# A change to a kernel

A Trainium2 kernel in raw Bass. Each change is traced through the code before it is run; then its result is given, and at the end why.

## The inputs

From the reference program:

~~~python
D_MODEL = 1024
BATCH = 1
SEQ = 256
DEPTH = 2
CTX_LEN = 256
GRID_W = 64
EPS = 1e-6
MLA_HEADS = 4
MLA_Q_RANK = 256
MLA_KV_RANK = 128
MLA_NOPE = 64
MLA_ROPE = 32
MLA_V = 64
ROPE_BASE = 10000.0
Q_BLOCK = 128
NA_HEADS = 4
NA_DIM = 64
NA_KR = 8
NA_KC = 16
ML_HEADS = 4
ML_QK = 64
ML_V = 128
ML_CHUNK = 128
N_EXPERTS = 16
D_EXPERT = 1024
EC_FACTOR = 2
MLA_W = MLA_HEADS * MLA_V
NA_W = NA_HEADS * NA_DIM
ML_W = ML_HEADS * ML_V
IN_SIZES = (MLA_Q_RANK, MLA_KV_RANK, MLA_ROPE,
            NA_W, NA_W, NA_W,
            ML_HEADS * ML_QK, ML_HEADS * ML_QK, ML_W, ML_W, 4 * ML_HEADS,
            3 * D_MODEL)
D_IN = sum(IN_SIZES)
kernel_name = 'hybrid_mla_natten_mlstm_ecmoe_diffusion'
_drawn_inputs = setup_inputs
def setup_inputs(seed: int = 0) -> dict:
    key = jax.random.key(seed)
    ks = iter(jax.random.split(key, 32))
    nrm = lambda shape, scale: jax.random.normal(next(ks), shape, jnp.float32) * scale
    L, D = DEPTH, D_MODEL
    f_bias = jnp.linspace(3.0, 6.0, ML_HEADS)
    gate_base = jnp.concatenate([jnp.zeros(ML_HEADS), f_bias, jnp.zeros(ML_HEADS), f_bias])
    return {
        'x': nrm((BATCH, SEQ, D), 1.0),
        'c': nrm((BATCH, D), 1.0),
        'ctx': nrm((BATCH, CTX_LEN, D), 1.0),
        'c_ctx': nrm((D,), 1.0),
        'w_mod': nrm((L, D, 6 * D), 0.5 * D ** -0.5),
        'b_mod': nrm((L, 6 * D), 0.02),
        'g_pre1': 1.0 + nrm((L, D), 0.02),
        'g_post1': 1.0 + nrm((L, D), 0.02),
        'g_pre2': 1.0 + nrm((L, D), 0.02),
        'g_post2': 1.0 + nrm((L, D), 0.02),
        'w_in': nrm((L, D, D_IN), D ** -0.5),
        'g_q': 1.0 + nrm((L, MLA_Q_RANK), 0.02),
        'g_kv': 1.0 + nrm((L, MLA_KV_RANK), 0.02),
        'w_uq': nrm((L, MLA_Q_RANK, MLA_HEADS, MLA_NOPE + MLA_ROPE), MLA_Q_RANK ** -0.5),
        'w_ukv': nrm((L, MLA_KV_RANK, MLA_HEADS, MLA_NOPE + MLA_V), MLA_KV_RANK ** -0.5),
        'rpb': nrm((L, NA_HEADS, 2 * NA_KR - 1, 2 * NA_KC - 1), 0.1),
        'b_ml_gates': gate_base + nrm((L, 4 * ML_HEADS), 0.1),
        'g_ml': 1.0 + nrm((L, ML_W), 0.02),
        'w_br_mla': nrm((L, MLA_W, D), MLA_W ** -0.5),
        'w_br_na': nrm((L, NA_W, D), NA_W ** -0.5),
        'w_br_ml': nrm((L, ML_W, D), ML_W ** -0.5),
        'w_out': nrm((L, D, D), D ** -0.5),
        'w_router': nrm((L, D, N_EXPERTS), D ** -0.5),
        'w_e1': nrm((L, N_EXPERTS, D, D_EXPERT), D ** -0.5),
        'w_e3': nrm((L, N_EXPERTS, D, D_EXPERT), D ** -0.5),
        'w_e2': nrm((L, N_EXPERTS, D_EXPERT, D), D_EXPERT ** -0.5),
    }
def setup_inputs(seed=0):
    import zlib
    import numpy as np
    out = dict(_drawn_inputs(seed))
    spreads = {}
    factors = {'g_post2': 3.091, 'g_q': 7.716, 'g_kv': 2.715, 'rpb': 5.281}
    for name, (base, spread) in spreads.items():
        noise = np.random.default_rng([zlib.crc32(name.encode()), seed]).standard_normal(out[name].shape)
        drawn = base * np.exp(spread * noise) if base else spread * noise
        out[name] = jnp.asarray(drawn.astype(out[name].dtype))
    for name, factor in factors.items():
        out[name] = (out[name] * factor).astype(out[name].dtype)
    return out
~~~

## The kernel

This version passes the check below. Parts that the changes do not touch are left out, as marked.

~~~python
from contextlib import ExitStack
import numpy as np
import concourse.bass as bass
from concourse import mybir
F32 = mybir.dt.float32
ALU = mybir.AluOpType
ACT = mybir.ActivationFunctionType
AX = mybir.AxisListType
P = 128
D = 1024
KD = D // P
CTX = 256
SEQ = 256
T = CTX + SEQ
EPS = 1e-6
NEG = -1e30
GRID_W = 64
HEADS = 4
# ... lines 19 to 21 left out
QK = NOPE + ROPE
NA_KR, NA_KC = 8, 16
RPB_R, RPB_C = 2 * NA_KR - 1, 2 * NA_KC - 1
ML_V = 128
N_EXP = 16
CAP = 32
GROUP = P // CAP
SLOTS = 8
# ... lines 30 to 44 left out
class Layer:
    def __init__(self, n):
        self.n = n
        self.streams = [0, 1] if n == 0 else [1]
# ... lines 49 to 52 left out
        self.ns = len(self.streams)
# ... lines 54 to 56 left out
        self.M = CAP * self.ns
        self.NT = P // self.M
        self.NW = D // self.NT
UNITS0, PAIRS0 = 32, 8
LAYER0 = dict(
    params_mg=16, params=64, wgp_ready=1, wuqr_ready=1, v_ones=1, rel_loaded=16 * 2 * HEADS, rel_mm=1, rel_turned=1, rel_ready=1,
    n1_rstd=4, n1_xn=4, n1_tr=KD, n1_lat=KD, n1_ctx=KD, n2_rstd=4, n2_xn=4, n2_tr=KD, n2_lat=KD, n2_ctx=KD,
    abs_f=1, log1p=1, rows_ready=1, rows_tr=1, cols_ready=1, sc_ready=HEADS, nm_ready=PAIRS0, e1_ready=4 * PAIRS0,
    exp_done=4 * PAIRS0, p_ready=PAIRS0, num_ready=2 * PAIRS0, num_used=2 * PAIRS0, head_rstd=1, hn_ready=1,
    hm_tr=HEADS, mlstm_out=HEADS, krw_ready=1, sq_ready=1, lowrank_ready=1, roped=1,
    attn_score=UNITS0, attn_max=UNITS0, attn_exp=UNITS0, attn_p=UNITS0, attn_tr=UNITS0, attn_pt=UNITS0,
# ... lines 68 to 74 stand in the diff
def before(name, l):
    return LAYER0[name] * l
def mod_steps(step):
# ... lines 78 to 99 left out
def ring_loads(layer):
    return [w for w in weight_loads(layer) if w[0] != "branch"]
# ... lines 102 to 106 left out
def _assign_banks():
    turn = 0
    for name in 2 * PROJECTIONS:
# ... lines 110 to 116 left out
        same = [i for i, c in enumerate(PROJECTION_BANK) if c == b]
        BANK_USED_BY.append(same[-1] if same else None)
        PROJECTION_BANK.append(b)
# ... lines 120 to 134 stand in the diff
        def sb(name, *shape):
            return stack.enter_context(nc.sbuf_tensor(name, [P, *shape], F32))
        sems = {}
        def sem(name):
            if name not in sems:
                sems[name] = stack.enter_context(nc.semaphore(name))
            return sems[name]
        layers = [Layer(0), Layer(1)]
        X = sb("X", 4, D)
        ring = sb("ring", SLOTS, SLOT)
# ... lines 145 to 172 left out
        def view(at, *dims):
            n = int(np.prod(dims))
            assert at + n <= ARENA, (at, dims)
            v = arena[:, at:at + n]
            if len(dims) == 1:
                return v
            names = "abcde"[:len(dims)]
            return v.rearrange(f"p ({' '.join(names)}) -> p {' '.join(names)}",
                               **{k: d for k, d in zip(names, dims)})
# ... lines 182 to 190 left out
        E = [view(14352 + 2048 * b, 4, T) for b in range(2)]
        rI, rF, rA, rS, rG = (view(18448 + 512 * b, T) for b in range(5))
        rM = rA
        R3 = view(21008, 3, T)
# ... lines 195 to 201 stand in the diff
        rs2 = view(13312, 2, T)
        qT = view(14336, HEADS, T)
        kT = view(16384, HEADS, T)
        vM = view(21520, 4, HEADS * 64)
        krt = view(9728, 2, SEQ)
        kr_a, kr_b = (krt[64:96, b, :] for b in range(2))
        qrt = view(12800, HEADS, SEQ)
# ... lines 209 to 211 left out
        early = [view(at, T) for at in (10240, 10752, 11264, 13824, 22544, 23056)]
# ... lines 213 to 218 left out
        tmp_m = view(20480, T)
        Ym = view(14336, 4, D)
        G1 = view(18432, 2, D)
# ... lines 222 to 249 stand in the diff
            return modT[:, l, vec // 2, k % 4, 2 * (vec % 2) + k // 4, s:s + 1]
        SH1, SC1, GT1, SH2, SC2, GT2 = range(6)
        def w_slot(n):
            return ring[:, n % SLOTS, :]
        landed = [sem(f"weights_landed_{i}") for i in range(SLOTS)]
        used = sem("weights_used")
# ... lines 256 to 258 left out
        def _(sp):
            sp.dma_start(vrow[0:8, :], c.rearrange("a (k p) -> (a k) p", p=P)).then_inc(small, 16)
            sp.dma_start(vrow[8:16, :], c_ctx.rearrange("(k p) -> k p", p=P)).then_inc(small, 16)
            sp.dma_start(vrow[16:20, :], g_q.rearrange("l (k p) -> (l k) p", p=P)).then_inc(small, 16)
            sp.dma_start(vrow[20:22, :], g_kv).then_inc(small, 16)
            sp.dma_start(vrow[22:30, :], g_ml.rearrange("l (k p) -> (l k) p", p=P)).then_inc(small, 16)
            sp.dma_start(rope_t[64:96, :, :], rope).then_inc(small, 16)
            for s, src in ((1, x), (0, ctx)):
                sp.dma_start(X[:, 2 * s:2 * s + 2, :], src.rearrange("a (c p) d -> p (a c) d", p=P)).then_inc(sem("x_loaded"), 16)
            def load(n, dst, src):
                if n >= SLOTS:
                    sp.wait_ge(used, n - SLOTS + 1)
                sp.dma_start(dst, src).then_inc(landed[n % SLOTS], 16)
            for l in range(2):
                n = BASE[l]
                for kind, lw, *a in weight_loads(l):
                    if kind == "branch":
                        jp = a[0]
                        if jp < 2:
                            sp.wait_ge(sem("attn_score"), before("attn_score", l) + len(layers[l].units) // 2 + 1)
                        else:
                            sp.wait_ge(sem("mg_branch"), before("mg_branch", l) + 6 * (jp - 1))
                        cols = slice(jp * BLK, (jp + 1) * BLK)
                        for k0, w in ((0, w_br_mla), (2, w_br_na), (4, w_br_ml)):
                            k1 = k0 + w.shape[1] // P
                            sp.dma_start(branches[jp % 2][:, k0:k1, :], w[lw, :, cols].rearrange("(k p) n -> p k n", p=P))\
                              .then_inc(sem(f"branch_landed_{jp % 2}"), 16)
                        continue
                    if kind == "mod":
                        load(n, w_slot(n), w_mod[lw, a[1] * P:(a[1] + 1) * P, a[0] * SLOT:(a[0] + 1) * SLOT])
                    elif kind == "in":
                        load(n, w_slot(n)[:, 0:KD * a[1]].rearrange("p (k n) -> p k n", k=KD),
                             w_in[lw, :, a[0]:a[0] + a[1]].rearrange("(k p) n -> p k n", p=P))
                    else:
# ... lines 293 to 307 stand in the diff
            sp.wait_ge(sem("out_stored"), 32)
        @block.gpsimd
        def _(pool):
            done = [0]
            def own(ins):
                done[0] += 1
                ins.then_inc(sem("pool_own"), 1)
# ... lines 315 to 345 left out
            def mod_rows_wait():
                pool.wait_ge(sem("mod_rows_loaded"), rows_loaded[0])
                pool.nop().then_inc(sem("mod_rows_ready"), 1)
# ... lines 349 to 388 left out
            def gates_weights(l):
# ... lines 390 to 393 left out
                for d in range(2):
                    for f in range(2):
                        at = (2 * d + f) * HEADS
# ... lines 397 to 408 left out
            def rel_bias(l):
                pool.wait_ge(sem("mlstm_out"), before("mlstm_out", l) + HEADS)
                for r in range(2):
                    for h in range(HEADS):
                        at = ((l * HEADS + h) * RPB_R + NA_KR - 1 - 2 - r) * RPB_C + NA_KC - GRID_W
# ... lines 414 to 416 left out
                half = NA_KC // 2
# ... lines 418 to 424 left out
                pool.nop().then_inc(sem("rel_ready"), 1)
            mod_rows_wait()
            for l in range(2):
                for f in range(2):
                    for d in range(2):
                        p0 = 64 * f + 32 * d
                        at = (2 * d + f) * HEADS
# ... lines 432 to 440 left out
            for l, L in enumerate(layers):
                pool.wait_ge(sem("x_post1"), before("x_post1", l) + L.nt)
                pool.memset(Ya[:, :, :], 0.0).then_inc(sem("ya_added"), 1)
# ... lines 444 to 446 left out
                pool.wait_ge(sem("routed"), before("routed", l) + 2 * L.ns)
                if l == 0:
                    pool.wait_ge(sem("logits"), 1)
                    router_load(1)
                for si in range(L.ns):
                    for c2 in range(2):
# ... lines 453 to 464 stand in the diff
                    rel_bias(1)
        @block.tensor
        def _(pe):
            taken = [0]
            def next_slot():
                n = taken[0]
                taken[0] += 1
                pe.wait_ge(landed[n % SLOTS], 16 * uses(n))
                return w_slot(n)
            def transpose(o, i, n):
                return pe.transpose(o, i, ident[0:n, 0:n])
            def mod_product(o, k):
# ... lines 477 to 480 left out
                mm.then_inc(used, 1)
# ... lines 482 to 490 left out
            def mod_turn(o):
# ... lines 492 to 494 left out
                if o:
                    pe.wait_ge(sem("mod_col"), o)
# ... lines 497 to 537 left out
            for l, L in enumerate(layers):
# ... lines 539 to 771 left out
                for t in L.chunks:
                    for nb in range(D // BLK):
                        if o >= 6:
                            pe.wait_ge(sem("wo_taken"), before("wo_taken", l) + o - 5)
                        for k in range(KD):
                            mm = pe.matmul(ps[:, o % 6, 0:BLK], merged[:, k, t * P:(t + 1) * P], wo[nb][:, k, :],
                                           start=k == 0, stop=k == KD - 1)
                            if k == 0 and t == L.chunks[-1] and nb:
                                mm.then_inc(used, 1)
                        mm.then_inc(sem("wo_ready"), 1)
                        o += 1
                    if t == L.chunks[0]:
                        if l == 0:
                            mod_turn(3)
                        pe.wait_ge(sem("mod_col"), 6 if l else 4)
                        spread_gate(1)
                pe.wait_ge(sem("wo_ready"), before("wo_ready", l) + o)
                pe.nop().then_inc(used, 1)
# ... lines 790 to 802 left out
                for c2 in range(2):
                    for si, s in enumerate(L.streams):
                        t = 2 * s + c2
                        at = (c2 * L.ns + si) * N_EXP
# ... lines 807 to 812 left out
                for c2 in range(2):
                    mm = transpose(ps[0:R, 2, c2 * P:(c2 + 1) * P],
                                   aff[:, c2 * L.ns:(c2 + 1) * L.ns, :].rearrange("p s e -> p (s e)"), P)
                mm.then_inc(sem("affT_tr"), 1)
                if l == 0:
                    pe.wait_ge(sem("mod_col"), 5)
                spread_gate(2)
                pe.wait_ge(sem("rank_ready"), before("rank_ready", l) + 1)
                for c2 in range(2):
                    mm = transpose(ps[:, 3, 32 * c2:32 * c2 + R], csum[0:R, c2 * P:(c2 + 1) * P], R)
# ... lines 823 to 893 stand in the diff
            def own(ins):
                done[0] += 1
                ins.then_inc(sem("act_own"), 1)
                act.wait_ge(sem("act_own"), done[0])
            def copy(o, i):
                return act.activation(o, i, ACT.Copy)
            def rstd(o, i, n):
                own(act.activation(o, i, ACT.Ln, bias=eps_t[:, 0:1], scale=1.0 / n))
                return act.activation(o, o, ACT.Exp, scale=-0.5)
            def exp_ln():
                act.preload_act_table_set("natural_log_exp_and_others")
            def mod_cols(o):
# ... lines 906 to 908 left out
                copy(modT[:, l, g, :, :, :], src).then_inc(sem("mod_col"), 1)
            def norm_stat(which, t, junk):
                own(act.activation(junk, X[:, t, :], ACT.Square, accum_out=stat[:, t:t + 1]))
                rstd(stat[:, t:t + 1], stat[:, t:t + 1], D).then_inc(sem(f"n{which}_rstd"), 1)
            def norm_ctx(l, which, dst):
                n = f"n{which}"
                sc, sh = ((SC1, SH1), (SC2, SH2))[which - 1]
                for k in range(KD):
                    act.wait_ge(sem(f"{n}_tr"), before(f"{n}_tr", l) + k + 1)
                    act.activation(dst[:, k, 0:CTX], ps[:, k % 2, 0:CTX], ACT.Identity, bias=mod_col(l, sh, k, 0),
                                   scale=mod_col(l, sc, k, 0)).then_inc(sem(f"{n}_ctx"), 1)
# ... lines 920 to 926 left out
            def took(ins):
                ins.then_inc(sem("proj_taken"), 1)
# ... lines 929 to 931 left out
            act.activation(vrow[0:16, :], vrow[0:16, :], ACT.Silu).then_inc(sem("vrow_ready"), 1)
# ... lines 933 to 935 left out
            for s, at in ((1, 0), (0, 8)):
                ins = copy(cT[:, :, s:s + 1], vcol[:, at:at + 8].rearrange("p (k a) -> p k a", a=1))
            ins.then_inc(sem("vcol_ready"), 1)
            exp_ln()
            for l, L in enumerate(layers):
# ... lines 941 to 949 left out
                    act.wait_ge(sem("mod_col"), 1)
# ... lines 951 to 955 left out
                for p0, row in ((0, rI), (64, rF)):
                    act.activation(row[p0:p0 + 32, :], b[p0:p0 + 32, :], ACT.Identity, bias=bml[p0:p0 + 32, l:l + 1])
                    ins = act.activation(row[p0 + 32:p0 + 64, :].rearrange("p (s t) -> p s t", s=2)[:, :, ::-1],
                                         b[p0 + 32:p0 + 64, :].rearrange("p (s t) -> p s t", s=2), ACT.Identity,
                                         bias=bml[p0 + 32:p0 + 64, l:l + 1])
# ... lines 961 to 991 left out
                for t in L.chunks:
                    for h in range(HEADS):
                        ins = act.activation(E[0][:, t, 0:ML_V], hml[:, t, h, :], ACT.Square,
# ... lines 995 to 1011 left out
                for b2 in range(2):
                    ins = copy(kr[:, :, :, b2, :], w[:, :, :, 1 - b2, :])
# ... lines 1014 to 1028 left out
                scale = float(np.float32(QK) ** np.float32(-0.5))
# ... lines 1030 to 1073 left out
                def gate_rows_taken(which, G):
                    for si, s in enumerate(L.streams):
                        for half in range(2):
                            act.wait_ge(sem(f"g{which}_ready"), before(f"g{which}_ready", l) + 2 * si + half + 1)
                            copy(G[:, s, 512 * half:512 * half + 512], ps[:, gate_bank(which, 2 * si + half), :]).then_inc(sem(f"g{which}_taken"), 1)
                def post_stat(which, t, Y, junk):
                    own(act.activation(junk, Y[:, t, :], ACT.Square, accum_out=stat[:, 40 + t:41 + t]))
                    rstd(stat[:, 40 + t:41 + t], stat[:, 40 + t:41 + t], D).then_inc(sem(f"post{which}_rstd"), 1)
                o = 0
                for j, t in enumerate(L.chunks):
                    for nb in range(4):
                        act.wait_ge(sem("wo_ready"), before("wo_ready", l) + o + 1)
                        copy(Ym[:, t, nb * BLK:(nb + 1) * BLK], ps[:, o % 6, 0:BLK]).then_inc(sem("wo_taken"), 1)
# ... lines 1087 to 1101 left out
                copy(lgT[:, tq], ps[:, 0, tq]).then_inc(sem("lgT_ready"), 1)
                act.wait_ge(sem("lg_shift"), before("lg_shift", l) + 1)
                act.activation(lg[:, 0:2 * L.ns, :], lg[:, 0:2 * L.ns, :], ACT.Exp).then_inc(sem("lg_exp"), 1)
                if l == 0:
# ... lines 1106 to 1134 stand in the diff
            done = [0]
            def own(ins):
                done[0] += 1
                ins.then_inc(sem("dve_own"), 1)
                dve.wait_ge(sem("dve_own"), done[0])
            def mod_row(o):
                l, g = MOD_GROUPS[o]
                dst = mod_tmp[:, :] if g == 0 else gate_rows[:, 2 * l + g - 1, :]
                dve.wait_ge(used, mod_loaded(o))
                dve.wait_ge(sem("mod_rows_ready"), o + 1)
                own(dve.tensor_tensor(dst, ps[:, 6, :], b_row[:, :], ALU.add))
                dve.scalar_tensor_tensor(out=dst, in0=dst, scalar=one_add[:, g:g + 1], in1=g_row[:, :],
                                         op0=ALU.add, op1=ALU.mult).then_inc(sem("mod_row"), 1)
            def norm_rows(l, which, j, t, dst):
# ... lines 1149 to 1153 left out
                dve.tensor_scalar(a, b, stat[:, t:t + 1], None, ALU.mult).then_inc(sem(f"{n}_xn"), 1)
            def norm_lat(l, which, hdst):
                n = f"n{which}"
                sc, sh = ((SC1, SH1), (SC2, SH2))[which - 1]
                for k in range(KD):
                    dve.wait_ge(sem(f"{n}_tr"), before(f"{n}_tr", l) + k + 1)
                    dve.tensor_scalar(hdst[:, k, CTX:T], ps[:, 2 + k % 2, 0:SEQ], mod_col(l, sc, k, 1), mod_col(l, sh, k, 1),
                                      ALU.mult, ALU.add).then_inc(sem(f"{n}_lat"), 1)
            dve.wait_ge(sem("consts_ready"), 1)
            for l, L in enumerate(layers):
# ... lines 1164 to 1166 left out
                if l == 0:
                    mod_row(0)
                    dve.wait_ge(sem("mod_col"), 1)
# ... lines 1170 to 1174 left out
                dve.scalar_tensor_tensor(out=rA[fg, :], in0=rF[fg, :], scalar=-1.0, in1=rF[fg, :],
                                         op0=ALU.mult, op1=ALU.max).then_inc(sem("abs_f"), 1)
# ... lines 1177 to 1185 left out
                for d in range(2):
# ... lines 1187 to 1194 left out
                    ins = dve.tensor_scalar(natural(R3[:, 2, :]), plain(rM), -1.0, None, ALU.mult)
# ... lines 1196 to 1209 left out
                def weigh(u):
                    h, d = L.pairs[u]
                    dve.wait_ge(sem("sc_ready"), before("sc_ready", l) + h + 1)
                    for s in range(4):
# ... lines 1214 to 1218 left out
                        ins = dve.tensor_tensor(e, sc, e, ALU.mult)
                    ins.then_inc(sem("p_ready"), 1)
                def head_out(u):
                    h, d = L.pairs[u]
                    r = 32 * d + h
                    for pi in range(nt // 2):
# ... lines 1225 to 1234 left out
                        for ti in range(2):
                            hh = hml[:, ta + ti, h, :]
                            if d == 0:
                                ins = dve.tensor_scalar(hh, b[:, ti, 0:ML_V], stat[:, 48 + ti:49 + ti], None, ALU.mult)
                            else:
                                ins = dve.scalar_tensor_tensor(out=hh, in0=b[:, ti, 0:ML_V], scalar=stat[:, 48 + ti:49 + ti],
# ... lines 1241 to 1258 left out
                for h in range(HEADS):
                    dve.wait_ge(sem("hm_tr"), before("hm_tr", l) + h + 1)
                    at = COL_GML + 4 * l + h
# ... lines 1262 to 1273 left out
                for c2 in range(2):
                    at = COL_GQ + 2 * l + c2
# ... lines 1276 to 1318 left out
                for u in range(24):
                    jp, m, half = u // 6, (u // 2) % 3, u % 2
# ... lines 1321 to 1325 left out
                    else:
# ... lines 1327 to 1329 left out
                        ins = dve.tensor_tensor(dst, dst, tmp_m[:, tq], ALU.add)
# ... lines 1331 to 1338 left out
                def post(which, j, t, Y, G, tmp):
                    s = t // 2
                    if t % 2 == 0:
                        dve.wait_ge(sem(f"g{which}_taken"), before(f"g{which}_taken", l) + 2 * L.streams.index(s) + 2)
# ... lines 1343 to 1345 left out
                    dve.tensor_tensor(X[:, t, :], X[:, t, :], tmp, ALU.add).then_inc(sem(f"x_post{which}"), 1)
# ... lines 1347 to 1355 left out
                ns = L.ns
# ... lines 1357 to 1363 left out
                dve.tensor_tensor(lgs, lgp, per_token(52), ALU.add).then_inc(sem("lg_shift"), 1)
# ... lines 1365 to 1367 left out
                dve.tensor_tensor(af, lgs, per_token(60), ALU.mult).then_inc(sem("aff_ready"), 1)
# ... lines 1369 to 1373 left out
                own(dve.tensor_scalar(msk[0:R, :], wk[0][0:R, :], 0.0, None, ALU.is_lt))
                own(dve.tensor_tensor_scan(out=affT[0:R, :], data0=ones[0:R, 0:1].to_broadcast([R, SEQ]), data1=msk[0:R, :],
                                           initial=0.0, op0=ALU.mult, op1=ALU.add))
                own(dve.tensor_tensor(csum[0:R, :], affT[0:R, :], msk[0:R, :], ALU.mult))
                dve.tensor_scalar(csum[0:R, :], csum[0:R, :], -1.0, None, ALU.add).then_inc(sem("rank_ready"), 1)
                dve.wait_ge(sem("rank_tr"), before("rank_tr", l) + 1)
                own(dve.tensor_copy(pmT[:, :, 0:R], ps[:, 3, 0:64].rearrange("p (c r) -> p c r", c=2)[:, :, 0:R]))
                io = iota[:, :].rearrange("p (a j) -> p a j", a=1).to_broadcast([P, N_EXP, CAP])
                for si in range(ns):
                    for c2 in range(2):
# ... lines 1384 to 1419 stand in the diff
                    dve.wait_ge(sem("x_post2"), 4)
def uses(n):
    return n // SLOTS + 1
def mod_loaded(o):
    l = 1 if o == 5 else 0
    return BASE[l] + ring_loads(l).index(("mod", *MOD_GROUPS[o], KD - 1)) + 1
# ... lines 1426 to 1443 left out
def paired(b):
    return slice(2 * P * (b // 2) + b % 2, 2 * P * (b // 2) + 2 * P, 2)
def y_piece(L, j):
    return (j % 2, (j // 2) * L.NW) if L.ns == 2 else (0, j * L.NW)
# ... lines 1448 to 1468 left out
~~~

## The check

Each version is built for the chip and then run in the instruction-level simulator with its race detector on. The run must end, and the outputs must be finite and agree with the reference within bounds. A version can fail by a data race, a semaphore race, a deadlock, NaN or inf, wrong values, a read of memory that it has not written, or a refusal by the build. The simulator fills memory that was never written with NaN and refuses most reads of bytes that still belong to an earlier tile. The race detector takes semaphore waits and drains, with what follows from them, as order. Queue order serves between TensorE's matmuls and transposes, except in the row-tile case below; on another engine it does not order a compute instruction's write after an earlier compute instruction's read, whatever the distance. It also counts as data races, when nothing orders them, two engines on one PSUM bank and 32-partition quadrant, reads included; two matmuls from different row tiles of one tiling mode into one bank and quadrant; and two Pool instructions in which different Q7 cores both read or both write the same 16 partitions, the cores being counted from each operand's start partition. A wait on an engine's compute instruction covers its earlier compute instructions. Most reads of SBUF or PSUM bytes last written under another tensor's name are refused, padding included.

## Change 1, to the kernel above

~~~diff
--- before.py
+++ after.py
@@ -68,7 +68,7 @@
     attn_v=UNITS0 // 2, attn_o=UNITS0 // 2, mg_gate=18, mg_sig=24, mg_branch=24, mg_used=24, merged=KD,
     wo_ready=16, wo_taken=16, g1_ready=4, g1_taken=4, g2_ready=4, g2_taken=4, post1_rstd=4, post2_rstd=4,
     x_post1=4, x_post2=4, logit_parts=1, lgT_ready=1, logits=1, lg_shift=1, lg_exp=1, aff_ready=1, affT_tr=1, rank_ready=1, rank_tr=1,
-    routed=4, gathered=16, staged=4, gt_tr=4, gt_ready=4, xs_lat=8, xs_ctx=8, silu=N_EXP,
+    routed=4, weighted=1, gathered=16, gt_tr=4, gt_ready=4, xs_lat=16, xs_ctx=16, silu=N_EXP,
     hid_ready=N_EXP, hid_tr=N_EXP, hidT_ready=N_EXP, y_taken=N_EXP,
     scattered=32, ya_added=33,
 )
@@ -120,15 +120,20 @@
 _assign_banks()
 def pj_index(l, name):
     return l * len(PROJECTIONS) + PROJECTIONS.index(name)
-EXP_LOADS = 12
-LOOP_LOADS = GROUP * EXP_LOADS
-LOOPS = N_EXP // GROUP
+GROUPS = N_EXP // GROUP
+EXPERT_LOADS = []
+for _e in range(N_EXP + 1):
+    if _e < N_EXP:
+        EXPERT_LOADS += [(_e, m, q) for m in range(2) for q in range(4)]
+    if _e:
+        EXPERT_LOADS += [(_e - 1, 2, q) for q in range(4)]
 BASE = []
 _n = 0
 for _l in range(2):
     BASE.append(_n)
-    _n += len(ring_loads(_l)) + LOOPS * LOOP_LOADS
-LOOP_BASE = [BASE[l] + len(ring_loads(l)) for l in range(2)]
+    _n += len(ring_loads(_l)) + len(EXPERT_LOADS)
+def expert_load(l, e, m, q):
+    return BASE[l] + len(ring_loads(l)) + EXPERT_LOADS.index((e, m, q))
 def backbone(nc, x, c, ctx, c_ctx, w_mod, b_mod, g_pre1, g_post1, g_pre2, g_post2, w_in, g_q, g_kv, w_uq, w_ukv,
              rpb, b_ml_gates, g_ml, w_br_mla, w_br_na, w_br_ml, w_out, w_router, w_e1, w_e3, w_e2, rope, out):
     with ExitStack() as stack:
@@ -195,7 +200,7 @@
         gcol = view(22544, 4, 64)
         enm = view(22800, 4, 64)
         xn1 = view(12304, 4, D)
-        junk1 = view(21056, D)
+        junk1 = view(10240, D)
         cq = view(10240, 2, T)
         ckv = view(11264, T)
         sq = view(11776, 3, T)
@@ -222,28 +227,27 @@
         tmp1 = view(20480, D)
         junk_y = view(21504, D)
         xn2 = view(0, 4, D)
-        G2 = view(18944, 2, D)
         Ssel = view(4096, 2, 2, 512)
         Sg = view(6144, 2, 2, 512)
         h2T = view(8192, KD, T)
-        XST = view(8192, KD, GROUP, 64)
-        stg = view(10240, 2, 2, P)
-        GT = view(10752, 2, SEQ)
-        Yg = view(11264, 2, D)
-        Ya = view(13312, 4, D)
-        sgh = view(17408, 512)
-        hid = view(17920, 512)
-        hidT = view(18432, 512)
+        XST = [view(8192 + 2048 * b, KD, GROUP, 64) for b in range(2)]
+        Yg = view(12288, 2, D)
+        Ya = view(14336, 4, D)
+        sgh = view(18432, 512)
+        hid = view(18944, 512)
+        hidT = view(19456, 512)
+        G2 = view(19968, 2, D)
         tmp2 = view(9216, D)
         junk2 = view(8192, D)
-        aff = view(20992, 4, N_EXP)
-        lg = view(21056, 4, N_EXP)
-        affT = view(21120, SEQ)
-        lgT = view(21376, T)
-        wk = [view(21376 + 256 * b, SEQ) for b in range(2)]
-        msk = view(21888, SEQ)
-        csum = view(22144, SEQ)
-        pmT = view(22400, 2, 32)
+        aff = view(22016, 4, N_EXP)
+        lg = view(22080, 4, N_EXP)
+        affT = view(22144, SEQ)
+        lgT = view(22400, T)
+        wk = [view(22400 + 256 * b, SEQ) for b in range(2)]
+        GT = view(22400, 2, SEQ)
+        msk = view(22912, SEQ)
+        csum = view(23168, SEQ)
+        pmT = view(23424, 2, 32)
         ps = stack.enter_context(nc.psum_tensor("ps", [P, 8, 512], F32))
         COL_C, COL_GQ, COL_GKV, COL_GML = 0, 16, 20, 22
         def mod_col(l, vec, k, s):
@@ -293,15 +297,10 @@
                         load(n, w_slot(n).rearrange("p (k n) -> p k n", k=KD),
                              w_out[lw, :, a[0] * BLK:(a[0] + 1) * BLK].rearrange("(k p) n -> p k n", p=P))
                     n += 1
-                with sp.Fori(0, LOOPS) as i:
-                    for e in range(GROUP):
-                        for m, w in enumerate((w_e1, w_e3, w_e2)):
-                            we = w[l].rearrange("(i e) (q p k) n -> i e q p (k n)", e=GROUP, q=4, p=P)
-                            for q in range(4):
-                                n = LOOP_BASE[l] + e * EXP_LOADS + m * 4 + q
-                                sp.wait_ge(used, i * LOOP_LOADS + (n - SLOTS + 1))
-                                sp.dma_start(w_slot(n), we[bass.ds(i, 1), e, q].rearrange("i p m -> p (i m)"))\
-                                  .then_inc(landed[n % SLOTS], 16)
+                for e, m, q in EXPERT_LOADS:
+                    w = (w_e1, w_e3, w_e2)[m][l, e].rearrange("(q p k) n -> q p (k n)", q=4, p=P)
+                    load(n, w_slot(n), w[q])
+                    n += 1
             for s in range(2):
                 sp.wait_ge(sem("x_post2"), before("x_post2", 1) + s + 1)
                 sp.dma_start(out[0, s * P:(s + 1) * P, :], X[:, 2 + s, :]).then_inc(sem("out_stored"), 16)
@@ -453,12 +452,7 @@
                         g_ = aff[:, c2 * L.ns + si, :].rearrange("p (e j) -> p e j", j=1).to_broadcast([P, N_EXP, CAP])
                         own(pool.tensor_tensor(Sg[:, si, c2, :].rearrange("p (e j) -> p e j", e=N_EXP),
                                                Ssel[:, si, c2, :].rearrange("p (e j) -> p e j", e=N_EXP), g_, ALU.mult))
-                with pool.Fori(0, LOOPS) as i:
-                    pool.wait_ge(sem("gathered"), before("gathered", l) + i * (2 * L.ns) + 1)
-                    for si in range(L.ns):
-                        for c2 in range(2):
-                            ins = pool.tensor_copy(stg[:, si, c2, :], Sg[:, si, c2, bass.ds(i * P, P)])
-                    ins.then_inc(sem("staged"), 1)
+                pool.nop().then_inc(sem("weighted"), 1)
                 if l == 0:
                     gates_weights(1)
                     v_ones(1)
@@ -823,71 +817,101 @@
                 mm.then_inc(sem("rank_tr"), 1)
                 pe.wait_ge(sem("g2_taken"), before("g2_taken", l) + 2 * L.ns)
                 M, NT, NW = L.M, L.NT, L.NW
-                NB_ = 4 * L.ns
-                with pe.Fori(0, LOOPS) as i:
-                    pe.wait_ge(sem("ya_added"), before("ya_added", l) + i * NB_ + 1)
-                    for si, s in enumerate(L.streams):
-                        pe.wait_ge(sem("routed"), before("routed", l) + 2 * (si + 1))
-                        for k in range(KD):
-                            for c2 in range(2):
-                                mm = pe.matmul(ps[:, 2 * si + k // 4, (k % 4) * P:(k % 4 + 1) * P],
-                                               xn2[:, 2 * s + c2, k * P:(k + 1) * P],
-                                               Ssel[:, si, c2, bass.ds(i * P, P)], start=c2 == 0, stop=c2 == 1)
-                            if k % 4 == 3:
-                                mm.then_inc(sem("gathered"), 1)
-                    for e in range(GROUP):
-                        def slot(j):
-                            n = LOOP_BASE[l] + e * EXP_LOADS + j
-                            pe.wait_ge(landed[n % SLOTS], i * (16 * LOOP_LOADS // SLOTS) + 16 * uses(n))
-                            return w_slot(n).rearrange("p (k n) -> p k n", k=2)
-                        b0 = 2 * (e % 2)
-                        for m in range(2):
-                            for q in range(4):
-                                if e == 0 and m == 0 and q % 2 == 0:
-                                    pe.wait_ge(sem("xs_lat"), before("xs_lat", l) + 2 * i + (q // 2 + 1))
-                                    if L.ns == 2:
-                                        pe.wait_ge(sem("xs_ctx"), before("xs_ctx", l) + 2 * i + (q // 2 + 1))
-                                w = slot(4 * m + q)
-                                for k in range(2):
-                                    kk = 2 * q + k
-                                    for j in range(NT):
-                                        mm = pe.matmul(ps[M * j:M * j + M, b0 + m, 0:NW], XST[:, kk, e, 0:M],
-                                                       w[:, k, j * NW:(j + 1) * NW], start=kk == 0, stop=kk == KD - 1)
-                                mm.then_inc(used, 1)
-                        pe.wait_ge(sem("hid_ready"), before("hid_ready", l) + i * GROUP + (e + 1))
-                        nb = NW // P
-                        for b in range(nb):
-                            mm = transpose(ps[:, 4 + e % 2, b * P:(b + 1) * P], hid[:, paired(b)], P)
-                        mm.then_inc(sem("hid_tr"), 1)
-                        pe.wait_ge(sem("hidT_ready"), before("hidT_ready", l) + i * GROUP + (e + 1))
-                        if e >= 2:
-                            pe.wait_ge(sem("y_taken"), before("y_taken", l) + i * GROUP + (e - 1))
-                        for q in range(4):
-                            w = slot(8 + q)
-                            for k in range(2):
-                                kk = 2 * q + k
-                                lhs = hidT[:, (kk % nb) * P + (kk // nb) * M:(kk % nb) * P + (kk // nb) * M + M]
-                                for j in range(NT):
-                                    mm = pe.matmul(ps[M * j:M * j + M, 6 + e % 2, 0:NW], lhs,
-                                                   w[:, k, j * NW:(j + 1) * NW], start=kk == 0, stop=kk == KD - 1)
-                            mm.then_inc(used, 1)
-                        if e == 0:
-                            pe.wait_ge(sem("staged"), before("staged", l) + i + 1)
-                            for si in range(L.ns):
+                nb, NB_, batches = NW // P, 4 * L.ns, 2 * L.ns
+                def gather(g):
+                    if g >= 2:
+                        pe.wait_ge(sem("ya_added"), before("ya_added", l) + 1 + NB_ * (g - 1))
+                    for b in range(batches):
+                        per = KD // batches
+                        for i in range(per):
+                            k = per * b + i
+                            for si, s in enumerate(L.streams):
+                                at = (i * L.ns + si) * P
                                 for c2 in range(2):
-                                    mm = transpose(ps[:, 5, (2 * si + c2) * P:(2 * si + c2 + 1) * P], stg[:, si, c2, :], P)
-                            mm.then_inc(sem("gt_tr"), 1)
-                            pe.wait_ge(sem("gt_ready"), before("gt_ready", l) + i + 1)
-                    pe.wait_ge(sem("y_taken"), before("y_taken", l) + i * GROUP + GROUP)
+                                    mm = pe.matmul(ps[:, 4 + b, at:at + P], xn2[:, 2 * s + c2, k * P:(k + 1) * P],
+                                                   Ssel[:, si, c2, g * P:(g + 1) * P], start=c2 == 0, stop=c2 == 1)
+                        mm.then_inc(sem("gathered"), 1)
+                def turn_gates(g):
+                    if g == 0:
+                        pe.wait_ge(sem("weighted"), before("weighted", l) + 1)
+                    last = batches * min(g + 2, GROUPS)
+                    pe.wait_ge(sem("xs_lat"), before("xs_lat", l) + last)
+                    if L.ns == 2:
+                        pe.wait_ge(sem("xs_ctx"), before("xs_ctx", l) + last)
+                    for si in range(L.ns):
+                        for c2 in range(2):
+                            mm = transpose(ps[:, 4, (2 * si + c2) * P:(2 * si + c2 + 1) * P],
+                                           Sg[:, si, c2, g * P:(g + 1) * P], P)
+                    mm.then_inc(sem("gt_tr"), 1)
+                def scatter(g):
+                    pe.wait_ge(sem("y_taken"), before("y_taken", l) + (g + 1) * GROUP)
+                    pe.wait_ge(sem("gt_ready"), before("gt_ready", l) + g + 1)
+                    pe.wait_ge(sem("ya_added"), before("ya_added", l) + 1 + NB_ * g)
                     for o in range(NB_):
                         si, c2, half = o // 4, (o // 2) % 2, o % 2
                         if o >= 4:
-                            pe.wait_ge(sem("ya_added"), before("ya_added", l) + i * NB_ + (o - 4 + 2))
-                        pe.matmul(ps[:, o % 4, :], GT[:, si, c2 * P:(c2 + 1) * P], Yg[:, si, half * 512:(half + 1) * 512],
+                            pe.wait_ge(sem("ya_added"), before("ya_added", l) + NB_ * g + (o - 4 + 2))
+                        pe.matmul(ps[:, 4 + o % 4, :], GT[:, si, c2 * P:(c2 + 1) * P], Yg[:, si, half * 512:(half + 1) * 512],
                                   start=True, stop=True).then_inc(sem("scattered"), 1)
-                taken[0] += LOOPS * LOOP_LOADS
+                def expert_in(e, m):
+                    for q in range(4):
+                        if e % GROUP == 0 and m == 0:
+                            x_at = batches * (e // GROUP) + (q * batches) // 4 + 1
+                            pe.wait_ge(sem("xs_lat"), before("xs_lat", l) + x_at)
+                            if L.ns == 2:
+                                pe.wait_ge(sem("xs_ctx"), before("xs_ctx", l) + x_at)
+                        w = next_slot().rearrange("p (k n) -> p k n", k=2)
+                        if q == 0 and e:
+                            if m == 0:
+                                pe.wait_ge(sem("silu"), before("silu", l) + e)
+                            else:
+                                pe.wait_ge(sem("hid_ready"), before("hid_ready", l) + e)
+                        for k in range(2):
+                            kk = 2 * q + k
+                            for j in range(NT):
+                                mm = pe.matmul(ps[M * j:M * j + M, m, 0:NW], XST[e // GROUP % 2][:, kk, e % GROUP, 0:M],
+                                               w[:, k, j * NW:(j + 1) * NW], start=kk == 0, stop=kk == KD - 1)
+                        mm.then_inc(used, 1)
+                def turn_units(e):
+                    pe.wait_ge(sem("hid_ready"), before("hid_ready", l) + e + 1)
+                    for b in range(nb):
+                        mm = transpose(ps[:, 2, b * P:(b + 1) * P], hid[:, paired(b)], P)
+                    mm.then_inc(sem("hid_tr"), 1)
+                def expert_out(e):
+                    pe.wait_ge(sem("hidT_ready"), before("hidT_ready", l) + e + 1)
+                    if e:
+                        pe.wait_ge(sem("y_taken"), before("y_taken", l) + e)
+                    for q in range(4):
+                        w = next_slot().rearrange("p (k n) -> p k n", k=2)
+                        for k in range(2):
+                            kk = 2 * q + k
+                            lhs = hidT[:, (kk % nb) * P + (kk // nb) * M:(kk % nb) * P + (kk // nb) * M + M]
+                            for j in range(NT):
+                                mm = pe.matmul(ps[M * j:M * j + M, 3, 0:NW], lhs,
+                                               w[:, k, j * NW:(j + 1) * NW], start=kk == 0, stop=kk == KD - 1)
+                        mm.then_inc(used, 1)
+                pe.wait_ge(sem("ya_added"), before("ya_added", l) + 1)
+                pe.wait_ge(sem("routed"), before("routed", l) + 2 * L.ns)
+                gather(0)
+                for e in range(N_EXP + 1):
+                    if e < N_EXP:
+                        expert_in(e, 0)
+                    if e:
+                        turn_units(e - 1)
+                    g, at = divmod(e, GROUP)
+                    if at == 1 and g:
+                        scatter(g - 1)
+                    if at == 2 and g + 1 < GROUPS:
+                        gather(g + 1)
+                    if at == 3:
+                        turn_gates(g)
+                    if e < N_EXP:
+                        expert_in(e, 1)
+                    if e:
+                        expert_out(e - 1)
+                scatter(GROUPS - 1)
                 if l == 0:
-                    pe.wait_ge(sem("ya_added"), 8 * LOOPS + 1)
+                    pe.wait_ge(sem("ya_added"), 8 * GROUPS + 1)
         @block.scalar
         def _(act):
             done = [0]
@@ -1106,29 +1130,38 @@
                     mod_cols(4)
                 gate_rows_taken(2, G2)
                 act.preload_act_table(ACT.Silu)
-                M, NT, NW = L.M, L.NT, L.NW
-                with act.Fori(0, LOOPS) as i:
-                    if L.ns == 2:
-                        for k in range(KD):
-                            if k % 4 == 0:
-                                act.wait_ge(sem("gathered"), before("gathered", l) + i * 4 + (k // 4 + 1))
-                            ins = act.activation(XST[:, k, :, 0:CAP],
-                                                 ps[:, k // 4, (k % 4) * P:(k % 4 + 1) * P].rearrange("p (e j) -> p e j", e=GROUP),
-                                                 ACT.Identity, bias=mod_col(l, SH2, k, 0), scale=mod_col(l, SC2, k, 0))
-                            if k % 4 == 3:
-                                ins.then_inc(sem("xs_ctx"), 1)
-                    for e in range(GROUP):
-                        act.wait_ge(used, i * LOOP_LOADS + (LOOP_BASE[l] + e * EXP_LOADS + 4))
-                        act.activation(sgh[:, 0:NW], ps[:, 2 * (e % 2), 0:NW], ACT.Silu).then_inc(sem("silu"), 1)
-                        act.wait_ge(sem("hid_tr"), before("hid_tr", l) + i * GROUP + (e + 1))
-                        copy(hidT[:, 0:NW], ps[:, 4 + e % 2, 0:NW]).then_inc(sem("hidT_ready"), 1)
-                        if e == 0:
-                            act.wait_ge(sem("gt_tr"), before("gt_tr", l) + i + 1)
-                            copy(GT[:, 0:L.ns, :], ps[:, 5, 0:256 * L.ns].rearrange("p (s t) -> p s t", s=L.ns))\
-                                .then_inc(sem("gt_ready"), 1)
+                NW, batches = L.NW, 2 * L.ns
+                def gathered_ctx(g):
+                    for k in range(KD):
+                        b, i = divmod(k, 2)
+                        if i == 0:
+                            act.wait_ge(sem("gathered"), before("gathered", l) + batches * g + b + 1)
+                        ins = act.activation(XST[g % 2][:, k, :, 0:CAP],
+                                             ps[:, 4 + b, 2 * i * P:(2 * i + 1) * P].rearrange("p (e j) -> p e j", e=GROUP),
+                                             ACT.Identity, bias=mod_col(l, SH2, k, 0), scale=mod_col(l, SC2, k, 0))
+                        if i == 1:
+                            ins.then_inc(sem("xs_ctx"), 1)
+                if L.ns == 2:
+                    gathered_ctx(0)
+                for e in range(N_EXP + 1):
+                    if e < N_EXP:
+                        act.wait_ge(used, expert_load(l, e, 0, 3) + 1)
+                        if e:
+                            act.wait_ge(sem("hid_ready"), before("hid_ready", l) + e)
+                        act.activation(sgh[:, 0:NW], ps[:, 0, 0:NW], ACT.Silu).then_inc(sem("silu"), 1)
+                    if e:
+                        act.wait_ge(sem("hid_tr"), before("hid_tr", l) + e)
+                        copy(hidT[:, 0:NW], ps[:, 2, 0:NW]).then_inc(sem("hidT_ready"), 1)
+                    g, at = divmod(e, GROUP)
+                    if at == 2 and g + 1 < GROUPS and L.ns == 2:
+                        gathered_ctx(g + 1)
+                    if at == 3:
+                        act.wait_ge(sem("gt_tr"), before("gt_tr", l) + g + 1)
+                        copy(GT[:, 0:L.ns, :], ps[:, 4, 0:256 * L.ns].rearrange("p (s t) -> p s t", s=L.ns))\
+                            .then_inc(sem("gt_ready"), 1)
                 exp_ln()
                 for j, t in enumerate(L.chunks):
-                    act.wait_ge(sem("ya_added"), before("ya_added", l) + 4 * L.ns * (LOOPS - 1) + 2 * (j + 1) + 1)
+                    act.wait_ge(sem("ya_added"), before("ya_added", l) + 4 * L.ns * (GROUPS - 1) + 2 * (j + 1) + 1)
                     post_stat(2, t, Ya, junk2)
         @block.vector
         def _(dve):
@@ -1384,36 +1417,48 @@
                         s_ = Ssel[:, si, c2, :].rearrange("p (e j) -> p e j", e=N_EXP)
                         pm = pmT[:, c2, si * N_EXP:(si + 1) * N_EXP].rearrange("p (e j) -> p e j", j=1)
                         dve.tensor_tensor(s_, io, pm.to_broadcast([P, N_EXP, CAP]), ALU.is_equal).then_inc(sem("routed"), 1)
-                M, NT, NW = L.M, L.NT, L.NW
-                NB_ = 4 * ns
-                dve.wait_ge(sem("ya_added"), before("ya_added", l) + 1)
-                with dve.Fori(0, LOOPS) as i:
-                    so = ns - 1
+                NW, NB_, batches = L.NW, 4 * ns, 2 * ns
+                def gathered_lat(g):
+                    per = KD // batches
                     for k in range(KD):
-                        if k % 4 == 0:
-                            dve.wait_ge(sem("gathered"), before("gathered", l) + i * (2 * ns) + (2 * so + k // 4 + 1))
-                        ins = dve.tensor_scalar(XST[:, k, :, so * CAP:(so + 1) * CAP],
-                                                ps[:, 2 * so + k // 4, (k % 4) * P:(k % 4 + 1) * P].rearrange("p (e j) -> p e j", e=GROUP),
+                        b, i = divmod(k, per)
+                        if i == 0:
+                            dve.wait_ge(sem("gathered"), before("gathered", l) + batches * g + b + 1)
+                        at = (i * ns + ns - 1) * P
+                        ins = dve.tensor_scalar(XST[g % 2][:, k, :, (ns - 1) * CAP:ns * CAP],
+                                                ps[:, 4 + b, at:at + P].rearrange("p (e j) -> p e j", e=GROUP),
                                                 mod_col(l, SC2, k, 1), mod_col(l, SH2, k, 1), ALU.mult, ALU.add)
-                        if k % 4 == 3:
+                        if i == per - 1:
                             ins.then_inc(sem("xs_lat"), 1)
-                    for e in range(GROUP):
-                        dve.wait_ge(sem("silu"), before("silu", l) + i * GROUP + (e + 1))
-                        dve.wait_ge(used, i * LOOP_LOADS + (LOOP_BASE[l] + e * EXP_LOADS + 8))
-                        dve.tensor_tensor(hid[:, 0:NW], sgh[:, 0:NW], ps[:, 2 * (e % 2) + 1, 0:NW], ALU.mult)\
-                            .then_inc(sem("hid_ready"), 1)
-                        dve.wait_ge(used, i * LOOP_LOADS + (LOOP_BASE[l] + (e + 1) * EXP_LOADS))
-                        for j in range(4):
-                            si, at = y_piece(L, j)
-                            ins = dve.tensor_copy(Yg[e * CAP:(e + 1) * CAP, si, at:at + NW],
-                                                  ps[j * CAP:(j + 1) * CAP, 6 + e % 2, 0:NW])
-                        ins.then_inc(sem("y_taken"), 1)
+                def scatter_add(g):
                     for o in range(NB_):
                         si, c2, half = o // 4, (o // 2) % 2, o % 2
                         y = Ya[:, 2 * L.streams[si] + c2, half * 512:(half + 1) * 512]
-                        dve.wait_ge(sem("scattered"), before("scattered", l) + i * NB_ + (o + 1))
-                        dve.tensor_tensor(y, y, ps[:, o % 4, :], ALU.add).then_inc(sem("ya_added"), 1)
-                dve.wait_ge(sem("ya_added"), before("ya_added", l) + NB_ * LOOPS + 1)
+                        dve.wait_ge(sem("scattered"), before("scattered", l) + g * NB_ + (o + 1))
+                        dve.tensor_tensor(y, y, ps[:, 4 + o % 4, :], ALU.add).then_inc(sem("ya_added"), 1)
+                dve.wait_ge(sem("ya_added"), before("ya_added", l) + 1)
+                gathered_lat(0)
+                for e in range(N_EXP + 1):
+                    g, at = divmod(e, GROUP)
+                    if at == 1 and g:
+                        scatter_add(g - 1)
+                    if at == 2 and g + 1 < GROUPS:
+                        gathered_lat(g + 1)
+                    if e < N_EXP:
+                        dve.wait_ge(sem("silu"), before("silu", l) + e + 1)
+                        dve.wait_ge(used, expert_load(l, e, 1, 3) + 1)
+                        dve.tensor_tensor(hid[:, 0:NW], sgh[:, 0:NW], ps[:, 1, 0:NW], ALU.mult)\
+                            .then_inc(sem("hid_ready"), 1)
+                    if e:
+                        ee = (e - 1) % GROUP
+                        dve.wait_ge(used, expert_load(l, e - 1, 2, 3) + 1)
+                        for j in range(4):
+                            si, at = y_piece(L, j)
+                            ins = dve.tensor_copy(Yg[ee * CAP:(ee + 1) * CAP, si, at:at + NW],
+                                                  ps[j * CAP:(j + 1) * CAP, 3, 0:NW])
+                        ins.then_inc(sem("y_taken"), 1)
+                scatter_add(GROUPS - 1)
+                dve.wait_ge(sem("ya_added"), before("ya_added", l) + NB_ * GROUPS + 1)
                 for j, t in enumerate(L.chunks):
                     post(2, j, t, Ya, G2, tmp2)
                 if l == 0:
~~~

### Trace

1. Hunks in order.
 - Counts: `staged` is dropped, `weighted=1` added, `xs_lat`/`xs_ctx` become 16.
 - Load list: `EXPERT_LOADS` interleaves expert e's first two matrices with expert e-1's third; `BASE` and `expert_load` follow.
 - Arena: `junk1` moves to 10240, `XST` gets two buffers (8192, 10240), `Yg`, `Ya`, `sgh`, `hid`, `hidT`, `G2` and the router tiles shift, `GT` goes to 22400, `stg` is removed.
 - SP: the hardware loop becomes an unrolled loop through `load`.
 - Pool: staging is replaced by a nop that increments `weighted`.
 - PE: software-pipelined experts; banks 0 and 1 for the two input products, 2 for the turned hidden units, 3 for the output, 4–7 for gather, gate turn and scatter.
 - Act and DVE: unrolled loops to match, with `gathered_ctx` and `gathered_lat`.

2. Does the load order match consumption? The list runs (0,0,q), (0,1,q), (1,0,q), (1,1,q), (0,2,q), and so on. PE runs `expert_in(e, 0)`, `expert_in(e, 1)`, `expert_out(e-1)`, each taking four `next_slot()`. At e=0 that is 8 slots, at e=1 12, at e=16 the final 4: 8+15*12+4=192, which is 16*12. `used` rises by one per slot, so Act's `expert_load(l, e, 0, 3) + 1` names the fourth product of that matrix. SP waits on `used` at `n - SLOTS + 1`, hence slots are reused only after their matmuls.

3. Do the hidden buffers stay ordered? `expert_in(e,0)` waits `silu` ≥ e before rewriting bank 0; `expert_in(e,1)` waits `hid_ready` ≥ e before bank 1. DVE writes `hid` for e after `used` covers `expert_in(e,1)`, which follows `turn_units(e-1)` on PE. Act rewrites `sgh` after `hid_ready` ≥ e. `hidT` is rewritten after `hid_tr`, an increment later than the matmuls of `expert_out(e-2)`. Bank 2 is rewritten only after PE waited the previous `hidT_ready`, and bank 3 waits `y_taken` ≥ e. All of these have a line.

4. Does the pipeline stall? At iteration 5, PE's `scatter(0)` needs `y_taken` 4, which DVE gives at iteration 4 for expert 3, and `gt_ready` 1, given at iteration 3. DVE starts iteration 5 with `scatter_add(0)`, so PE's waits at o=4..7 are fed. At iteration 2, DVE blocks in `gathered_lat(1)` until PE's `gather(1)`, and PE needs only `hid_ready` 2 before it, which DVE gave at iteration 1. The tail, `scatter(3)`, needs `y_taken` 16 from iteration 16. No cycle appears.

5. Are banks 4–7 free at each reuse by PE? `gather(1)` at iteration 2 follows `expert_in(0, 0)`, whose q=3 wait reaches 4 batches (two streams) or 2 (one stream). `turn_gates(0)` waits two groups of `xs_*`. `gather(2)` waits `ya_added` at 1+NB_. `turn_gates(3)` at iteration 15 has no direct wait for the adds of `scatter(2)`, but `turn_units(13)` at iteration 14 waits `hid_ready` 14, which DVE issues after `scatter_add(2)`; a wait on an engine's compute instruction covers its earlier compute instructions. PE's reuse closes.

6. Who reads banks 4–7 between the gather and the reuse? In layer 0 there are two streams, so `batches` is 4 and `per` is 2. PE places both streams in one bank: `at = (i * L.ns + si) * P`, output `ps[:, 4 + b, at:at + P]`. For b=0 and g=0, bank 4 holds stream 0 in columns 0–127 and 256–383, stream 1 in 128–255 and 384–511. One increment of `gathered` follows.

7. Act's `gathered_ctx(0)` then waits `gathered` ≥ 1 and reads `ps[:, 4 + b, 2 * i * P:(2 * i + 1) * P]`, bank 4 on all 128 partitions. DVE's `gathered_lat(0)` waits the same value and reads `ps[:, 4 + b, at:at + P]` with `at = (i * ns + ns - 1) * P`, bank 4 on all 128 partitions too. Is there an order between these reads? Act's waits within `gathered_ctx` are only on `gathered`; DVE's within `gathered_lat` are only on `gathered`. `xs_ctx` is waited only by PE, and so is `xs_lat`. DVE's earlier `ya_added` wait concerns Pool's memset. No edge runs Act to DVE or back.

8. Could disjoint columns excuse it? The Trainium skill's PSUM page states that ScalarE and VectorE reading one bank and 32-partition quadrant together raise the collision error even at disjoint columns, reads against reads included. The check counts the same pair as a race. The removed code kept the two apart: Act read `ps[:, k // 4, ...]`, banks 0–1, and DVE `ps[:, 2 * so + k // 4, ...]`, banks 2–3. The norm code likewise uses `k % 2` for Act and `2 + k % 2` for DVE. The separation is gone here.

9. Middle and last trips: at g=1 (iteration 2) both engines wait `gathered` 5 to 8 and read banks 4–7 pairwise again; g=3 at iteration 10 does the same with 13 to 16. In layer 1 there is one stream, so Act skips `gathered_ctx` and the pair does not arise. The fault sits in layer 0, first at bank 4.

10. Remaining places. `GT` at 22400 takes over the `wk` and `lgT` bytes; Act writes it after `gt_tr`, behind PE's `routed` wait, so DVE's reads are done. `junk1` no longer lies over `G2` (19968–22016), and in layer 1 its bytes were last `XST[1]`. `Sg` is now read by PE until iteration 15 while Pool goes on to `gates_weights(1)` and `v_ones(1)`; their targets and waits are left out, so nothing rests on that. `msk` ends at 23168, where `csum` starts; `pmT` ends at 23488, below the passing `early` end of 23568. Operands are legal: Pool still touches no PSUM.

11. Weighing: weight order, semaphore counts, buffer rotation and progress hold on the printed lines. The Act and DVE reads of one bank in layer 0's gather have no ordering edge on any schedule, and they occur at the first gather, before any expert output. The forecast is a data race reported as a PSUM bank conflict between the scalar and vector engines on bank 4.

Verdict before the run: it fails with a data race (chance of passing: 4 in 100).

### Result

The version failed with a data race.

~~~text
PsumBankConflict: PSUM bank conflict (core 0): Activation READ(ps) and the earlier DVE READ(ps) both use PSUM bank 4, partitions 0-31, and nothing orders them: the earlier instruction is DVE instruction #398 and engine Activation is only synchronized with DVE instructions through #396.
Prior Instruction I-9673 : DVE TensorScalarPtr out=[dt.float32@arena_set+8480:[[23568, 128], [64, 4], [1, 32]]] in=[dt.float32@ps_set+2432:[[4096, 128], [1, 128]], dt.float32@modT_set+73:[[192, 128], [1, 1]], dt.float32@modT_set+45:[[192, 128], [1, 1]]] op0=AluOpType.mult reverse0=False op1=AluOpType.add reverse1=False apply_transpose=False is_tensor_scalar_addr=False is_scalar_tensor_tensor=False is_tensor_tensor_scan=False negate_second_output=False  update:S[xs_lat]++1
Current Instruction I-8106 : ACT Activation wait:S[gathered]>=1 out=[dt.float32@arena_set+8192:[[23568, 128], [64, 4], [1, 32]]] in=[dt.float32@ps_set+2048:[[4096, 128], [1, 128]], dt.float32@modT_set+36:[[192, 128], [1, 1]], dt.float32@modT_set+64:[[192, 128], [1, 1]], 0] func=ActivationFunctionType.Identity 
~~~

## Trying a fix

Steps 7 and 8 found this. The DVE read at `ps_set+2432` is stream 1 of k=1 and updates `xs_lat`; the Activation read at `ps_set+2048` is stream 0 of k=0, waiting only on `gathered`. Act must wait for that `xs_lat` count, which already follows `gathered`.

~~~diff
--- before.py
+++ after.py
@@ -1136,5 +1136,5 @@
                         b, i = divmod(k, 2)
                         if i == 0:
-                            act.wait_ge(sem("gathered"), before("gathered", l) + batches * g + b + 1)
+                            act.wait_ge(sem("xs_lat"), before("xs_lat", l) + batches * g + b + 1)
                         ins = act.activation(XST[g % 2][:, k, :, 0:CAP],
                                              ps[:, 4 + b, 2 * i * P:(2 * i + 1) * P].rearrange("p (e j) -> p e j", e=GROUP),
~~~

DVE raises `xs_lat` on its last read of each bank, four times per group in layer 0, so Act's count covers both reads and, through DVE, the matmuls. PE's `gather` waits on nothing from Act between its batches, and DVE's `gathered_lat` needs only `gathered`, so no cycle appears. PE already waits for both `xs_` counts before reuse. The remaining risk is a hidden fault in Pool's left-out lines. Chance of passing: 80 in 100.

The patched version passed the check.

The run bears out the cause: with Act's `gathered` wait replaced by one on `xs_lat`, the check passes; the patched version was not run on a chip. The patch cures the fault and keeps the change's layout and pipelining. It fixes one order, though the rule would also allow the opposite order or separate banks: in layer 0 Act can no longer start on a bank until DVE has finished its reads there, though DVE may meanwhile read the next bank.

## Why change 1 failed

The deciding rule comes from the Trainium skill's PSUM page and from the check: ScalarE and VectorE may not be in one PSUM bank and 32-partition quadrant at once, reads included, whatever the columns. Before the change no wait between the two readers was needed, because each stream had its own pair of banks. On a chip, overlapping reads can raise `PSUM_COLLISION` and return wrong data, by the same page. Not run on a chip.

The trace in hindsight. Steps 6 to 8 decided it: shared bank, shared release, no edge between Act and DVE, and reads counted even at disjoint columns.

A false step: step 4, "PE needs only `hid_ready` 2 before it". Ahead of `gather(1)`, `expert_in(2, 0)` also waits `silu` ≥ 2 and four `landed` slots, and iteration 1's `expert_out(0)` waits `hidT_ready` ≥ 1. Those waits close no cycle through DVE's `gathered_lat(1)`. Step 10's "no longer lies over `G2`" is inexact too: the old `junk1` (21056–22080) lay above the old `G2` (18944–20992), and the move keeps it off the new `G2`; nothing in the verdict rests on it.

Step 10 left `Sg` against `gates_weights(1)` and `v_ones(1)` open because their lines are left out. The patched version leaves those lines as they were, so its pass means that the simulator accepted them. The pass also supports the load order, buffer rotation and progress in steps 2 to 5, where the patch alters only the point at which Act starts on a gathered bank.

To carry over. When a change packs results for two engines into one PSUM bank, list which engine reads each bank and quadrant and look for a semaphore edge between the readers; disjoint columns and a shared producer wait give none.
